# A change to a kernel

A Trainium2 kernel in raw Bass. Each change is traced through the code before it is run; then its result is given, and at the end why.

## The inputs

From the reference program:

~~~python
D_MODEL = 1024
BATCH = 1
SEQ = 256
DEPTH = 2
N_MIXERS = 2
POOL_WINDOWS = (2, 4, 8, 16)
N_POOL_GROUPS = len(POOL_WINDOWS)
POOL_GROUP_DIM = D_MODEL // N_POOL_GROUPS
HEAD_DIM = 64
N_HEADS = D_MODEL // HEAD_DIM
DIL_CONFIGS = ((128, 1), (512, 4), (2048, 16))
N_DIL_GROUPS = len(DIL_CONFIGS)
ATTN_WIDTH = N_HEADS * HEAD_DIM
QKV_WIDTH = N_DIL_GROUPS * 3 * ATTN_WIDTH
D_FF = 2816
MACARON_WEIGHT = 0.5
ALPHA = (2.0 * DEPTH) ** 0.25
BETA = (8.0 * DEPTH) ** -0.25
LN_EPS = 1e-5
MASK_VALUE = -1e30
CTX_LEN = 256
GRID_W = 64
EPS = 1e-6
N_MOD = 9
FNET_GROUPS = 4
FNET_GROUP_DIM = 128
FNET_DIM = FNET_GROUPS * FNET_GROUP_DIM
NA_HEADS = 8
NA_HEAD_DIM = 64
NA_DIM = NA_HEADS * NA_HEAD_DIM
NA_KH = 8
NA_KW = 16
AB_IN_DIM = FNET_DIM + 3 * NA_DIM
AB_OUT_DIM = FNET_DIM + NA_DIM
MLA_HEADS = 8
MLA_NOPE = 128
MLA_ROPE = 64
MLA_V = 128
MLA_Q_RANK = 384
MLA_KV_RANK = 128
MLA_IN_DIM = MLA_Q_RANK + MLA_KV_RANK + MLA_ROPE
ROPE_BASE = 10000.0
Q_BLOCK = 128
def setup_inputs(seed=0):
    out = dict(first_inputs(seed))
    for name, value in second_inputs(seed + 1).items():
        if name != "x":
            out[name + "_2"] = value
    return out
def setup_inputs(seed=0):
    import zlib
    import numpy as np
    out = dict(_drawn_inputs(seed))
    spreads = {}
    factors = {'norm_g_2': 8.0,
     'ab_rpb_2': 8.0,
     'mla_g_q_2': 8.0,
     'mla_g_kv_2': 24.094,
     'final_g_2': 7.884}
    for name, (base, spread) in spreads.items():
        noise = np.random.default_rng([zlib.crc32(name.encode()), seed]).standard_normal(out[name].shape)
        drawn = base * np.exp(spread * noise) if base else spread * noise
        out[name] = jnp.asarray(drawn.astype(out[name].dtype))
    for name, factor in factors.items():
        out[name] = (out[name] * factor).astype(out[name].dtype)
    return out
~~~

## The kernel

This version passes the check below. Parts that the changes do not touch are left out, as marked.

~~~python
from contextlib import ExitStack
import numpy as np
import concourse.bass as bass
from concourse import mybir
F32 = mybir.dt.float32
F32R = mybir.dt.float32r
ALU = mybir.AluOpType
ACT = mybir.ActivationFunctionType
AX_X = mybir.AxisListType.X
P = 128
S = 256
D = 1024
DC = D // P
F = 2816
FC = F // P
DEPTH = 2
# ... lines 17 to 22 left out
NA_HEADS = 8
# ... lines 24 to 29 left out
GRID_W = 64
GRID_H = S // GRID_W
RPB_H, RPB_W = 15, 31
UNIT = 2048
RAW_SLOTS = 4
SPLIT_SLOTS = 3
H_CHUNKS = 24
FAR = 1e32
class Engine:
    def __init__(self, sem):
        self.sem, self.count, self.queue, self.seen = sem, 0, [], {}
    def wait(self, *marks):
        for mark in marks:
            if isinstance(mark, list):
                self.wait(*mark)
            elif mark is not None and self.seen.get(mark[0].name, 0) < mark[1]:
                self.seen[mark[0].name] = mark[1]
                self.queue.append(lambda e, m=mark: e.wait_ge(m[0], m[1]))
    def run(self, op, *marks):
        self.wait(*marks)
        self.count += 1
        self.queue.append(lambda e: op(e).then_inc(self.sem, 1))
        return (self.sem, self.count)
    def quiet(self, op, *marks):
        self.wait(*marks)
        self.queue.append(op)
    def dma(self, out, in_, slot, *marks):
        self.wait(*marks)
        slot[1] += 16
        self.queue.append(lambda e: e.dma_start(out, in_).then_inc(slot[0], 16))
        return (slot[0], slot[1])
# ... lines 61 to 63 left out
def build_program(nc, a, out):
    with ExitStack() as ctx:
        place = [nc.sbuf_base + (-nc.sbuf_base) % 64]
        def at(name, shape, dtype, offset):
# ... lines 68 to 77 left out
        m["in_hi"] = sb("in_hi", [P, DC, 2 * S], F32R)
        m["in_lo"] = sb("in_lo", [P, DC, 2 * S], F32R)
# ... lines 80 to 84 left out
        m["hi"] = [sb(f"hi{i}", [P, UNIT], F32R) for i in range(SPLIT_SLOTS)]
        m["lo"] = [sb(f"lo{i}", [P, UNIT], F32R) for i in range(SPLIT_SLOTS)]
# ... lines 87 to 89 left out
        m["const"] = sb("const", [P, 2048])
        m["ident"] = sb("ident", [P, P])
        m["mean_w"] = sb("mean_w", [P, P])
        m["stat"] = sb("stat", [P, 4, 2 * S])
        m["cols"] = sb("cols", [P, 512])
# ... lines 95 to 98 left out
        m["rpb"] = sb("rpb", [NA_HEADS * RPB_H, P])
        m["ada_acc"] = sb("ada_acc", [P, 2, 512])
        m["ones"] = sb("ones", [P, 1])
        m["banks"] = [ctx.enter_context(nc.psum_tensor(f"bank{i}", [P, 512], F32)) for i in range(8)]
# ... lines 103 to 108 left out
        plan = []
        Program(nc, a, out, m, sems, plan, True).emit()
        program = Program(nc, a, out, m, sems, plan, False)
# ... lines 112 to 118 left out
class Program:
    def __init__(self, nc, a, out, m, sems, plan, dry):
        self.nc, self.a, self.out, self.m, self.plan, self.dry = nc, a, out, m, plan, dry
        self.pe, self.act, self.dve, self.pool, self.sync = (
            Engine(sems[n]) for n in ("pe", "act", "dve", "pool", "sync"))
        self.slot = {n: [sems[n], 0] for n in sems}
        self.loaded = self.at = self.split = self.taken = 0
        self.raw_landed, self.raw_read, self.hi_done, self.lo_done, self.used = {}, {}, {}, {}, {}
        self.next_bank, self.bank_free = 0, [None] * 8
        self.ada_halves = [(layer, n, half) for layer in range(DEPTH) for n in range(N_MOD * D // 512)
                           for half in range(2)]
        self.ada_period, self.ada_ticks = 3, 0
        self.ada_done, self.ada_summed, self.mod_ready = {}, None, [None] * DEPTH
        self.x_ready = [None] * (2 * DC)
        self.in_ready = []
        self.norm, self.norm_chunk_read = None, {}
        self.norm_added, self.norm_sum = {}, {}
        self.norming = None
        self.in_read = None
        self.h_read = None
        self.tmp_read = []
        self.stat_read = []
    def load_unit(self, i):
        parts = self.plan[i][0]
        for first, src in parts:
            n = src.shape[1] * src.shape[2]
# ... lines 145 to 150 stand in the diff
        before = self.used[j - SPLIT_SLOTS] if j >= SPLIT_SLOTS else None
        self.hi_done[j] = self.act.run(
            lambda e: e.activation(hi[:, 0:n], raw[:, 0:n], ACT.Copy), self.raw_landed[i], before)
        self.lo_done[j] = self.dve.run(
            lambda e: e.tensor_tensor(lo[:, 0:n], raw[:, 0:n], hi[:, 0:n].bitcast(F32), ALU.subtract),
            self.raw_landed[i], self.hi_done[j], before)
# ... lines 157 to 165 stand in the diff
                self.split_unit(self.at, self.split)
                self.split += 1
            self.at += 1
    def weights(self, src, parts=None, ahead=SPLIT_SLOTS):
        A, B = src.shape[1], src.shape[2]
        assert A * B <= UNIT and src.shape[0] == P
        j = self.taken
        self.taken += 1
        if self.dry:
            self.plan.append((parts or [(0, src)], A, B, None))
        else:
            self.split_until(j + ahead)
            self.pe.wait(self.hi_done[j], self.lo_done[j])
        s = j % SPLIT_SLOTS
        hi, lo = (self.m[k][s][:, 0:A * B].rearrange("p (a b) -> p a b", a=A) for k in ("hi", "lo"))
        return j, hi, lo
    def bank(self):
# ... lines 183 to 185 left out
        self.pe.wait(self.bank_free[b])
        self.bank_free[b] = "held"
# ... lines 188 to 191 left out
    def mm3(self, out, w, x, start, stop, mark=False):
# ... lines 193 to 195 left out
    def transpose(self, out, in_, mark=False):
        n = in_.shape[0]
        op = lambda e: e.transpose(out, in_, self.m["ident"][0:n, 0:n])
        return self.pe.run(op) if mark else self.pe.quiet(op)
    def project(self, w_dram, n_out, x, N, evacuate, backwards=False):
        K = w_dram.shape[0] // P
        view = w_dram.rearrange("(k p) n -> p k n", p=P)
        width = min(2 * P, n_out)
        for c0 in sorted(range(0, n_out, width), reverse=backwards):
            if self.norming and N == 2 * S:
                unit, hi, lo = self.weights(view[:, :, c0:c0 + width], ahead=SPLIT_SLOTS - 1)
                taken = self.start_product(unit, hi, lo)
            else:
                unit, hi, lo = self.weights(view[:, :, c0:c0 + width])
                taken = self.product(unit, hi, lo, width, K, x, N, self.advance if self.norming else None)
            for i, (b, ps, mark) in enumerate(taken):
                evacuate(c0 // P + i, b, ps, mark)
        return mark
    def project_gated(self, w_dram, layer, slot):
        x, x0, x1 = (self.stage_in(t0, n) for t0, n in ((0, 2 * S), (0, S), (S, S)))
        view = w_dram.rearrange("(k p) n -> p k n", p=P)
        residual = self.add_gated(layer, slot, (0, 1))
# ... lines 218 to 220 left out
        unit, hi, lo = self.weights(view[:, :, D - 2 * P:])
        for s in (0, 1):
            residual = self.add_gated(layer, slot, (s,))
# ... lines 224 to 233 left out
    def accumulate(self, hi, lo, taken, K, x, t0, n, midway=None):
# ... lines 235 to 245 left out
    def product(self, unit, hi, lo, width, K, x, N, midway=None):
        taken = self.open_banks(width)
        marks = self.accumulate(hi, lo, taken, K, x, 0, N, midway)
        self.used[unit] = marks[-1]
        return [(t[2], t[3], mark) for t, mark in zip(taken, marks)]
    def start_product(self, unit, hi, lo):
        taken = self.open_banks(2 * P)
        self.accumulate(hi, lo, taken, DC, self.stage_in(0, S), 0, S, self.advance)
        marks = self.accumulate(hi, lo, taken, DC, self.stage_in(S, S), S, S)
# ... lines 255 to 258 left out
        self.advance()
    def advance(self):
        if next(self.norming, "over") == "over":
            self.norming = None
    def stage_in(self, lo_t, n):
        hi, lo = self.m["in_hi"], self.m["in_lo"]
        streams = range(lo_t // S, (lo_t + n) // S)
        def chunk(k):
            ready = self.in_ready[k]
            self.pe.wait([ready[s] for s in streams] if isinstance(ready, dict) else ready)
# ... lines 269 to 336 stand in the diff
            return
        layer, n, half = self.ada_halves.pop(0)
        if self.dry:
            view = self.a["ada_w_2"][layer].rearrange("(k p) n -> p k n", p=P)
            src = view[:, 4 * half:4 * half + 4, 512 * n:512 * n + 512]
            self.plan.append(([(0, src)], 4, 512, (layer, n, half)))
        if half:
            self.ada_sum(layer, n)
    def ada_products(self, i, layer, n, half):
        m, acc = self.m, self.m["ada_acc"]
        raw = m["raw"][i % RAW_SLOTS][:, :].rearrange("p (k n) -> p k n", k=4)
        added = {c: self.ada_done.get((layer, n, 0)) for c in range(2)}
        for k in range(4):
            for c in range(2):
                o, w, factor = acc[:, c, :], raw[:, k, :], m["c_silu"][:, 4 * half + k, c:c + 1]
                if half == k == 0:
                    op = lambda e, o=o, w=w, f=factor: e.tensor_scalar(o, w, f, None, ALU.mult)
                else:
                    op = lambda e, o=o, w=w, f=factor: e.scalar_tensor_tensor(o, w, f, o, ALU.mult, ALU.add)
                mark = added[c] = self.dve.run(op, self.raw_landed[i], self.c_ready, self.ada_summed,
                                               added.get(c))
        self.raw_read[i] = self.ada_done[layer, n, half] = mark
    def ada_sum(self, layer, n):
        m, acc = self.m, self.m["ada_acc"]
        self.pe.wait(self.ada_done.get((layer, n, 1)), self.mean_ready)
        b, ps = self.bank()
        for j in range(4):
            for c in range(2):
                mark = self.mm(ps[:, 2 * j + c:2 * j + c + 1], acc[:, c, j * P:(j + 1) * P],
                               m["ones"][:, 0:1], mark=j == 3 and c == 1)
        self.ada_summed = mark
        bias = self.col[f"ada_b_2.{layer}"] + 4 * n
        bias = m["cols"][:, bias:bias + 4][:, :, None].broadcast_to([P, 4, 2])
        done = self.dve.run(lambda e: e.tensor_tensor(
# ... lines 371 to 377 stand in the diff
        gate, up = (w.rearrange("(k p) n -> p k n", p=P) for w in (w_gate, w_up))
        down = w_down.rearrange("(f p) n -> p f n", p=P)
        h_hi, h_lo = (m[k][:, :].rearrange("p (f t) -> p f t", t=N) for k in ("h_hi", "h_lo"))
        room = H_CHUNKS * S // N
        groups = [(0, FC)] if FC <= room else [(0, room), (room, FC)]
        gates = m["stat"]
        split_h = []
        for first, last in groups:
            h_ready = {}
            for f0 in range(first, last, 2):
                products = start(gate[:, :, 0:2 * P], up[:, :, 0:2 * P]) if start and f0 == 0 else []
                for w in (gate, up)[len(products):]:
                    if self.norming:
                        unit, hi, lo = self.weights(w[:, :, 0:2 * P], ahead=SPLIT_SLOTS - 1)
                        products.append(self.start_product(unit, hi, lo))
                        continue
                    unit, hi, lo = self.weights(w[:, :, f0 * P:f0 * P + 2 * P])
# ... lines 395 to 398 left out
                for f in (f0, f0 + 1):
# ... lines 400 to 402 left out
                    dh, dl = h_hi[:, f - first, :], h_lo[:, f - first, :]
                    slot_read = split_h[-2:-1] if len(split_h) > 1 else self.stat_read
                    silu = act.run(lambda e, s=s, g=g: e.activation(s, g[:, 0:N], ACT.Silu), g_mark,
                                   slot_read)
                    self.bank_free[bg] = silu
                    prod = dve.run(lambda e, s=s, u=u, o=h32: e.scalar_tensor_tensor(
                        o, s, 0.5, u[:, 0:N], ALU.mult, ALU.mult), silu, u_mark, slot_read)
                    self.bank_free[bu] = prod
                    hi_w = act.run(lambda e, o=dh, i=h32: e.activation(o, i, ACT.Copy), prod, self.h_read)
                    lo_w = dve.run(lambda e, o=dl, i=h32, h=dh: e.tensor_tensor(
                        o, i, h.bitcast(F32), ALU.subtract), hi_w, self.h_read)
                    split_h.append(lo_w)
                    h_ready[f] = [hi_w, lo_w]
                if extra and f0 == 4:
                    extra()
# ... lines 418 to 431 stand in the diff
                            mark = self.mm3(taken[d][1][:, 0:N],
                                            (hi[:, f - f0, d * P:d * P + P], lo[:, f - f0, d * P:d * P + P]),
                                            (h_hi[:, f - first, :], h_lo[:, f - first, :]),
                                            f == first, f == last - 1, mark=f == f1 - 1)
                        if f1 == last:
# ... lines 437 to 443 stand in the diff
                         for i, (f0, f1) in enumerate(parts)]
                for s in (0, 1):
                    taken = [self.bank(), self.bank()]
                    for (f0, f1), (unit, hi, lo) in zip(parts, units):
                        for d in range(2):
                            for f in range(f0, f1):
                                mark = self.mm3(
                                    taken[d][1][:, 0:S],
                                    (hi[:, f - f0, d * P:d * P + P], lo[:, f - f0, d * P:d * P + P]),
                                    [h[:, f - first, s * S:s * S + S] for h in (h_hi, h_lo)],
                                    f == first, f == last - 1, mark=f == f1 - 1)
                            if f1 == last:
                                b, ps = taken[d]
                                self.bank_free[b] = residual(by_stream + d, ps, mark, True, (s,))
                        if s == 1:
                            self.used[unit] = mark
                            if f0 == parts[0][0]:
# ... lines 461 to 463 left out
    def add_scaled(self, t0):
        def residual(d, ps, mark, last=True):
            x = self.m["x"][:, d, t0:t0 + S]
            done = self.dve.run(lambda e: e.scalar_tensor_tensor(
                x, x, ALPHA, ps[:, 0:S], ALU.mult, ALU.add), mark, self.x_ready[d])
            self.x_ready[d] = done
            self.feed_norm(d)
            return done
        return residual
    def add_gated(self, layer, slot, streams):
        def residual(d, ps, mark, last=True, part=streams):
            for s in part:
                x = self.m["x"][:, d, s * S:s * S + S]
                gate = self.m["mod"][:, layer, slot * DC + d, s:s + 1]
                p = ps[:, (s - part[0]) * S:(s - part[0] + 1) * S]
                done = self.dve.run(lambda e, x=x, g=gate, p=p: e.scalar_tensor_tensor(
# ... lines 480 to 487 left out
    def feed_norm(self, d, streams=(0,)):
        m, act, dve = self.m, self.act, self.dve
        kind, all_streams, _ = self.norm
        t0, N = streams[0] * S, S * len(streams)
# ... lines 492 to 502 left out
        elif d:
            total = tmp[:, 0, S:2 * S]
            first = x[:, 0, :] if d == 1 else total
# ... lines 506 to 513 left out
    def mean_of(self, stream, total):
        b, ps = self.bank()
        self.pe.wait(self.norm_added[stream], self.mean_ready)
        mark = self.mm(ps[:, 0:S], self.m["mean_w"][:, :], total, mark=True)
        self.norm_sum[stream] = (b, ps, mark)
        self.norm_chunk_read = {}
    def inv_root(self, b, ps, N, mark, factor, eps, silu_next=False, t0=0, meanwhile=None):
# ... lines 521 to 524 left out
        self.bank_free[b] = var
# ... lines 526 to 534 left out
    def layer_norm(self, index, permuted=False, split=True, meanwhile=None):
# ... lines 536 to 539 left out
        b, ps, mark = self.norm_sum[0]
        b2, ps2 = self.bank()
        step = 2
        for r0 in range(0, DC, step):
            r = slice(r0, r0 + step)
            mean = ps[:, 0:S][:, None, :].broadcast_to([P, step, S])
# ... lines 546 to 548 left out
            pe.wait(sq)
# ... lines 550 to 552 left out
        self.bank_free[b] = sub
# ... lines 554 to 558 left out
        low_parts = []
        for d in range(DC):
# ... lines 561 to 570 left out
            high = None
            if split:
                high = act.run(lambda e, hi=hi, c=c_, g=gain, b=bias: e.activation(
# ... lines 574 to 589 left out
        self.stat_read = [normed]
        self.tmp_read = [full, high, normed]
# ... lines 592 to 603 left out
    def rms_chunks(self, layer, shift, s, chunks, ready, *marks):
        m, act, dve = self.m, self.act, self.dve
        tmp = m["tmp"][:, :].rearrange("p (d t) -> p d t", d=DC)
        tok = slice(s * S, s * S + S)
        y = m["stat"][:, 1, tok]
        high = {}
# ... lines 610 to 614 left out
        for d in chunks:
            x, o, hi = (v[:, d, tok] for v in (m["x"], tmp, m["in_hi"]))
            g, sh = m["gain"][:, d, s:s + 1], m["mod"][:, layer, shift * DC + d, s:s + 1]
            scaled = dve.run(lambda e, o=o, x=x, g=g: e.scalar_tensor_tensor(
# ... lines 619 to 625 left out
    def rms_both(self, layer, i, shift, scale):
# ... lines 627 to 631 left out
        b, ps, mark0 = self.norm_sum[0]
# ... lines 633 to 635 left out
        self.in_ready = ready
# ... lines 637 to 639 left out
        b, ps, mark1 = self.norm_sum[1]
# ... lines 641 to 643 left out
        done = self.rms_chunks(layer, shift, 1, range(DC), ready, root1, mark1)
        self.stat_read = self.tmp_read = [done]
    def rms_mod(self, layer, i, shift, scale, s=0, silu_next=True):
        gained = self.rms_gain(layer, i, scale)
        b, ps, mark = self.norm_sum[s]
        y, root = self.inv_root(b, ps, S, mark, 1.0, RMS_EPS, silu_next=silu_next, t0=s * S)
        if not isinstance(self.in_ready[0], dict):
            self.in_ready = [{} for _ in range(DC)]
        done = self.rms_chunks(layer, shift, s, range(DC), self.in_ready, root, mark, gained)
        self.stat_read = self.tmp_read = [done]
    def pool_mixer(self):
        m, act, dve, pe, a = self.m, self.act, self.dve, self.pe, self.a
        PAD, W = 8, S + 16
        padded = m["tmp"][:, 0:DC * W].rearrange("p (d t) -> p d t", d=DC)
        sums = m["tmp"][:, DC * W:DC * W + 4 * W].rearrange("p (i d t) -> p i d t", i=2, d=2)
# ... lines 659 to 679 stand in the diff
                step = dve.run(lambda e, d=dst, s=src, n=n, h=half: e.tensor_tensor(
                    d, s[:, :, 0:n], s[:, :, h:h + n], ALU.add), step, u_ready[2 * g + 1])
                src, half = sums[:, i % 2], half * 2
# ... lines 683 to 698 stand in the diff
        for e_ in reversed(range(DC)):
            g, j = e_ // 2, (e_ % 2) * P
            pe.wait(mixed_ready[g])
            b, ps = self.bank()
            for c in range(2):
                k = 2 * g + c
                mark = self.mm3(ps[:, 0:S], (whi[:, k, j:j + P], wlo[:, k, j:j + P]),
                                (h_hi[:, k, :], h_lo[:, k, :]), c == 0, c == 1, mark=c == 1)
            t = m["stat"][:, 2 + e_ % 2, 0:S]
            scale = m["cols"][:, self.col["pool_scale"] + e_:][:, 0:1]
            hi, lo = h_hi[:, DC + e_, :], h_lo[:, DC + e_, :]
            scaled = act.run(lambda e, t=t, ps=ps, s=scale: e.activation(t, ps[:, 0:S], ACT.Copy, scale=s),
                             mark, prev[0], y_ready.get(e_ + 2), self.cols_ready)
            self.bank_free[b] = scaled
            high = act.run(lambda e, hi=hi, t=t: e.activation(hi, t, ACT.Copy), scaled)
            y_ready[e_] = dve.run(lambda e, lo=lo, t=t, hi=hi: e.tensor_tensor(
                lo, t, hi.bitcast(F32), ALU.subtract), high)
        self.used[unit] = mark
        self.stat_read = [y_ready[0]]
        residual = self.add_scaled(0)
        def add(d, b, ps, mark):
            self.bank_free[b] = residual(d, ps, mark)
        def y(k):
            pe.wait(y_ready[k])
            return h_hi[:, DC + k, :], h_lo[:, DC + k, :]
        self.h_read = self.project(a["pool_w_out"][0], D, y, S, add)
    def attend(self, items):
# ... lines 726 to 729 left out
        for step in range(n_items + 2):
            if step < n_items:
# ... lines 732 to 738 left out
                if it["bias"]:
                    ready = it["bias"](p, ps, [s["scores"], slot_free])
                    self.bank_free[b] = ready
                    src = p
                else:
                    ready, src = s["scores"], ps[:, 0:n]
# ... lines 745 to 751 left out
            if 1 <= step <= n_items:
# ... lines 753 to 757 left out
                pe.wait(s["exp"])
# ... lines 759 to 765 left out
            if step >= 2:
# ... lines 767 to 769 left out
                total, inv = (m["soft"][:, i, (step - 2) % 4:(step - 2) % 4 + 1] for i in (2, 3))
                b, ps = self.bank()
                pe.wait(s["back"], it.get("ready"))
# ... lines 773 to 777 left out
                done = dve.run(lambda e, o=it["o"], ps=ps, w=it["width"], inv=inv: e.tensor_scalar(
# ... lines 779 to 781 left out
    def turn_rows(self, rows, n_tiles, chunk0, n_chunks, ready):
        m, act, dve, pe = self.m, self.act, self.dve, self.pe
        N = n_tiles * P
        pe.wait(ready)
        marks = []
        for c in range(n_chunks):
# ... lines 788 to 792 left out
            high = act.run(lambda e, hi=hi, ps=ps: e.activation(hi, ps[:, 0:N], ACT.Copy), mark,
                           self.in_read)
            low = dve.run(lambda e, lo=lo, ps=ps, hi=hi: e.tensor_tensor(
# ... lines 796 to 798 left out
        self.tmp_read = [mark]
        return marks
    def value_rows(self, w_dram, x, n_tiles, dst):
# ... lines 802 to 805 left out
        done = []
        for c0 in range(0, n, width):
            unit, hi, lo = self.weights(view[:, :, c0:c0 + width])
            for t in range(n_tiles):
                b, ps = self.bank()
                for k in range(K):
                    xh, xl = x(k)
                    tok = slice(t * P, (t + 1) * P)
# ... lines 814 to 823 left out
    def dilated_mixer(self):
# ... lines 825 to 830 left out
        rows = m["tmp"][:, 0:2048].rearrange("p (t n) -> p t n", t=2)
# ... lines 832 to 834 left out
        for hq in range(HEADS // 4):
# ... lines 836 to 841 left out
            for g in range(DIL_GROUPS):
                for which, dst, factor in ((0, qT, HEAD ** -0.5), (1, kT, 1.0)):
                    def keep(c, b, ps, mark, g=g, dst=dst, factor=factor):
                        done = act.run(lambda e: e.activation(dst[:, g, c, :], ps[:, 0:S], ACT.Copy,
                                                              scale=factor), mark, self.h_read)
                        self.bank_free[b] = done
                        ready.append(done)
# ... lines 849 to 855 left out
            pe.wait(*ready)
            for h in range(4):
                for t in range(2):
# ... lines 859 to 873 left out
                    items.append(dict(
# ... lines 875 to 877 left out
                        o=rows[:, t, (hq * 4 + h) * HEAD:(hq * 4 + h + 1) * HEAD]))
            done, summed[hq % 2] = self.attend(items)
            self.tmp_read = [summed[hq % 2]]
        self.h_read = summed[(HEADS // 4 - 1) % 2]
        turned = self.turn_rows(lambda t: rows[:, t, :], 2, 0, DC, done)
        residual = self.add_scaled(0)
        tmp = m["stat"]
        def add(d, b, ps, mark):
            t = tmp[:, d % 2, 0:S]
            natural = ps[:, 0:S].rearrange("p (a b c) -> p c b a", a=4, b=4)
            copied = act.run(lambda e: e.activation(t.rearrange("p (c b a) -> p c b a", a=4, b=4), natural,
                                                    ACT.Copy), mark, self.x_ready[max(d - 2, 0)],
                             self.stat_read)
            self.bank_free[b] = copied
            residual(d, t, copied)
        self.in_ready = turned
        self.in_read = self.project(a["attn_w_out"][0], D, self.stage_in(0, S), S, add)
# ... lines 895 to 906 stand in the diff
    def na_bias_loads(self):
        bias = self.m["work"][:, 8192:8192 + 4096].rearrange("p (h t n) -> p h t n", h=NA_HEADS, t=2)
        self.na_bias, scratch, free = bias, self.a["scratch"], self.h_read
        self.sync.wait(self.rpb_stored)
        for h in range(NA_HEADS):
            for qr in range(GRID_H):
                row = h * RPB_H + RPB_H // 2 - qr
                src = bass.AP(scratch.tensor, row * GRID_W * P + GRID_W - 1,
                              [[P - 1, GRID_W], [GRID_W * P, GRID_H], [1, GRID_W]])
                p0 = (qr % 2) * GRID_W
                dst = bias[p0:p0 + GRID_W, h, qr // 2, :].rearrange("p (r c) -> p r c", r=GRID_H)
                self.na_bias_landed = self.sync.dma(dst, src, self.slot["bias"], free)
# ... lines 919 to 926 left out
    def fourier_na_mixer(self, layer):
        m, act, dve, pe, a = self.m, self.act, self.dve, self.pe, self.a
        w_in = a["ab_w_in_2"][0]
        N = 2 * S
# ... lines 931 to 935 left out
        def keeper(name, dst, factor=1.0):
            def keep(c, b, ps, mark):
                ready[name] = act.run(lambda e: e.activation(dst[:, c, :], ps[:, 0:N], ACT.Copy,
                                                             scale=factor), mark, self.h_read)
                self.bank_free[b] = ready[name]
# ... lines 941 to 945 left out
        pe.wait(ready["u"], self.const_tables)
# ... lines 947 to 957 left out
        v_done, self.in_read = self.value_rows(w_in[:, 1536:2048], x, 4, lambda t: v[:, t, :])
        next(bias_loads)
        turned = []
        pe.wait(spec_ready)
        for g in range(4):
# ... lines 963 to 968 left out
            high = act.run(lambda e, hi=hi, ps=ps: e.activation(hi, ps[:, 0:N], ACT.Copy), mark, self.in_read)
            low = dve.run(lambda e, lo=lo, ps=ps, hi=hi: e.tensor_tensor(
# ... lines 971 to 973 left out
        self.tmp_read = [mark]
        self.mask_na_bias()
        rows = m["tmp"][:, 0:2048].rearrange("p (t n) -> p t n", t=4)
        pe.wait(ready["q"], ready["k"], v_done)
# ... lines 978 to 993 left out
        done, summed = self.attend(items)
        self.h_read = summed
        turned += self.turn_rows(lambda t: rows[:, t, :], 4, 4, 4, done)
        self.in_ready = turned
        self.project_gated(a["ab_w_out_2"][0], layer, 5)
    def mla_mixer(self, layer):
        m, act, dve, pe, a = self.m, self.act, self.dve, self.pe, self.a
        N = 2 * S
# ... lines 1002 to 1005 left out
        tmp, work = m["tmp"], m["work"]
# ... lines 1007 to 1034 left out
        self.in_read = self.project(w_in[:, 512:576], 64, xk, N, keep_kr)
        pe.wait(ready["kr"], tables)
        b1, both = self.bank()
# ... lines 1038 to 1040 left out
        r0 = dve.run(lambda e: e.tensor_tensor(spare[:, 0:S], other[:, 0:S], sin, ALU.mult), m2, h_free, tables)
        self.bank_free[b2] = r0
        r1 = dve.run(lambda e: e.tensor_copy(kr[:, S:N], both[:, S:N]), m1, m2)
        r2 = dve.run(lambda e: e.tensor_tensor(kr[:, 0:S], both[:, 0:S], cos, ALU.mult))
        self.bank_free[b1] = r2
        kr_done = dve.run(lambda e: e.tensor_tensor(kr[:, 0:S], kr[:, 0:S], spare[:, 0:S], ALU.add), r0, r2)
        sq = m["tmp"][:, 1536:2560]
        def latent_norm(chunks, n, width, gain, his, los, marks):
            b, ps = self.bank()
            for d, c in enumerate(chunks):
                q = work[:, 7680 + d * n:7680 + (d + 1) * n]
                s = act.run(lambda e, q=q, c=c: e.activation(q, c, ACT.Square), marks[d], h_free)
                pe.wait(s)
# ... lines 1054 to 1065 left out
        kv_ready, mark = latent_norm([ckv], N, P, self.col["mla_g_kv_2"], [ckv_hi], [ckv_lo], [ready["kv"]])
        h_free = [h_free, mark]
        q_ready, mark = latent_norm([cq[:, c, :] for c in range(3)], S, Q_RANK, self.col["mla_g_q_2"],
                                    [cq_hi[:, c, :] for c in range(3)], [cq_lo[:, c, :] for c in range(3)],
                                    [ready[c] for c in range(3)])
        self.h_read = [h_free, mark]
        w_uq = a["mla_w_uq_2"][0].rearrange("(k p) n -> p k n", p=P)
        pe.wait(q_ready)
        for j in range(MLA_HEADS // 2):
            cols = w_uq[:, :, j * 384:(j + 1) * 384]
# ... lines 1076 to 1078 left out
            for part in range(3):
# ... lines 1080 to 1088 left out
                else:
# ... lines 1090 to 1092 left out
                    pe.wait(c1)
# ... lines 1094 to 1101 left out
        unit, hi, lo = self.weights(a["mla_w_uk_2"][0].rearrange("(k p) n -> p k n", p=P))
        pe.wait(kv_ready)
# ... lines 1104 to 1110 left out
        v_done, mark = self.value_rows(a["mla_w_uv_2"][0], lambda k: (ckv_hi, ckv_lo), 4,
                                       lambda t: v[:, t, :])
        self.tmp_read = [mark, kv_ready, q_ready]
        rows = m["tmp"][:, 0:2048].rearrange("p (t n) -> p t n", t=2)
        pe.wait(q_done, kn_done, v_done, kr_done)
# ... lines 1116 to 1127 left out
        done, summed = self.attend(items)
        self.h_read = summed
        turned = self.turn_rows(lambda t: rows[:, t, :], 2, 0, DC, done)
        residual = self.add_gated(layer, 5, (0,))
        def add(d, b, ps, mark):
            self.bank_free[b] = residual(d, ps, mark)
        self.in_ready = turned
        self.in_read = self.project(a["mla_w_o_2"][0], D, self.stage_in(0, S), S, add)
    def finish(self):
        m, dve, act, pe = self.m, self.dve, self.act, self.pe
        b, ps, mark = self.norm_sum[0]
        y, root = self.inv_root(b, ps, S, mark, 1.0, RMS_EPS)
        g0 = self.col["final_g_2"]
        rows = m["work"][:, 0:2048].rearrange("p (t n) -> p t n", t=2)
        out = self.out.rearrange("b (t p) d -> p (b t) d", p=P)
        for d in range(DC):
            x, g = m["x"][:, d, 0:S], m["cols"][:, g0 + d:g0 + d + 1]
            n = dve.run(lambda e, x=x, g=g: e.scalar_tensor_tensor(x, x, g, y, ALU.mult, ALU.mult), root)
            pe.wait(n)
# ... lines 1147 to 1149 left out
            o = rows[:, :, d * P:(d + 1) * P]
            done = act.run(lambda e, o=o, ps=ps: e.activation(
                o, ps[:, 0:S].rearrange("p (t n) -> p t n", t=2), ACT.Copy), mark, self.h_read)
            self.bank_free[b] = done
        self.sync.wait(self.sync.dma(out, rows, self.slot["out"], done))
    def emit(self):
        a = self.a
        self.setup()
        both = (0, 1)
        for i in range(DEPTH):
            w = [a[f"ffn1_w_{k}"][i] for k in ("gate", "up", "down")]
            extra = None
            if i == 0:
# ... lines 1163 to 1179 stand in the diff
        for layer in range(DEPTH):
            last = layer == DEPTH - 1
            w = [a[f"ffn_w_{k}_2"][layer, 0] for k in ("gate", "up", "down")]
            self.norm_of("rms", both, self.rms_both(layer, 1, 3, 4))
            self.ffn(*w, 2 * S, self.add_gated(layer, 2, both),
                     start=self.first_products if layer == 0 else None)
            if last:
                self.norm_of("rms")
                self.mla_mixer(layer)
                self.rms_mod(layer, 2, 6, 7)
                self.norm_of("rms")
            else:
                self.norm_of("rms", both, self.rms_both(layer, 2, 6, 7))
                self.fourier_na_mixer(layer)
                self.const_read = [self.h_read, self.dve_mark()]
# ... lines 1195 to 1199 left out
    def first_context_norm(self):
# ... lines 1201 to 1206 left out
    def first_products(self, gate, up):
        norm = self.norm
        latents, context = self.stage_in(0, S), self.stage_in(S, S)
        units, banks, products = [], [], []
# ... lines 1211 to 1220 left out
        for (unit, hi, lo), taken in zip(units, banks):
# ... lines 1222 to 1229 left out
def tables():
# ... lines 1231 to 1234 left out
        lo, hi = np.clip(t - w // 2, 0, S), np.clip(t + w // 2, 0, S)
# ... lines 1236 to 1240 left out
    d0 = np.where(dist <= 64, dist, FAR)
# ... lines 1242 to 1245 left out
        tiles.append(np.concatenate([d0[r], d1[r, r], d2[r, r]], axis=1))
# ... lines 1247 to 1252 left out
    col = t % GRID_W
# ... lines 1254 to 1257 left out
    inv = (10000.0 ** (-np.arange(0, 32, 2, dtype=f32) / f32(32))).astype(f32)
# ... lines 1259 to 1282 left out
def build(nc, shapes):
# ... lines 1284 to 1286 left out
    a["scratch"] = nc.dram_tensor("rpb_rows", (NA_HEADS * RPB_H, GRID_W, P), F32, kind="Internal").ap()
# ... lines 1288 to 1304 left out
~~~

## The check

Each version is built for the chip and then run in the instruction-level simulator with its race detector on. The run must end, and the outputs must be finite and agree with the reference within bounds. A version can fail by a data race, a semaphore race, a deadlock, NaN or inf, wrong values, a read of memory that it has not written, or a refusal by the build. The simulator fills memory that was never written with NaN and refuses most reads of bytes that still belong to an earlier tile. The race detector takes semaphore waits and drains, with what follows from them, as order. Queue order serves between TensorE's matmuls and transposes, except in the row-tile case below; on another engine it does not order a compute instruction's write after an earlier compute instruction's read, whatever the distance. It also counts as data races, when nothing orders them, two engines on one PSUM bank and 32-partition quadrant, reads included; two matmuls from different row tiles of one tiling mode into one bank and quadrant; and two Pool instructions in which different Q7 cores both read or both write the same 16 partitions, the cores being counted from each operand's start partition. A wait on an engine's compute instruction covers its earlier compute instructions. Most reads of SBUF or PSUM bytes last written under another tensor's name are refused, padding included.

## Change 1, to the kernel above

~~~diff
--- before.py
+++ after.py
@@ -145,6 +145,10 @@
             dst = self.m["raw"][i % RAW_SLOTS][:, first:first + n].rearrange("p (a b) -> p a b", b=src.shape[2])
             self.raw_landed[i] = self.sync.dma(dst, src, self.slot[f"raw{i % RAW_SLOTS}"],
                                                self.raw_read.get(i - RAW_SLOTS))
+    def load_until(self, end):
+        while self.loaded < min(end, len(self.plan)):
+            self.load_unit(self.loaded)
+            self.loaded += 1
     def split_unit(self, i, j):
         n, s = self.plan[i][1] * self.plan[i][2], j % SPLIT_SLOTS
         raw, hi, lo = self.m["raw"][i % RAW_SLOTS], self.m["hi"][s], self.m["lo"][s]
@@ -157,9 +161,7 @@
         self.raw_read[i] = [self.hi_done[j], self.lo_done[j]]
     def split_until(self, end):
         while not self.dry and self.split < end and self.at < len(self.plan):
-            while self.loaded < min(self.at + RAW_SLOTS, len(self.plan)):
-                self.load_unit(self.loaded)
-                self.loaded += 1
+            self.load_until(self.at + RAW_SLOTS)
             if self.plan[self.at][3]:
                 self.ada_products(self.at, *self.plan[self.at][3])
             else:
@@ -269,68 +271,70 @@
             return hi[:, k, lo_t:lo_t + n], lo[:, k, lo_t:lo_t + n]
         return chunk
     def setup(self):
-        m, a, act, dve, pe, sync, pool = self.m, self.a, self.act, self.dve, self.pe, self.sync, self.pool
+        m, a, dve, pe, sync = self.m, self.a, self.dve, self.pe, self.sync
         tok = m["tmp"][:, :].rearrange("p (s t d) -> p s t d", s=2, t=2)
+        x_in = sync.dma(tok[:, 0, :, :], a["x"].rearrange("b (t p) d -> p (b t) d", p=P), self.slot["tokens"])
         consts = sync.dma(m["ident"][:, :], a["k_ident"], self.slot["consts"])
-        x_in = sync.dma(tok[:, 0, :, :], a["x"].rearrange("b (t p) d -> p (b t) d", p=P), self.slot["tokens"])
-        mean = dve.run(lambda e: e.memset(m["mean_w"][:, :], 1.0 / D))
-        mean = dve.run(lambda e: e.memset(m["ones"][:, :], 1.0))
-        rows = m["work"]
-        plan = [
+        self.load_until(RAW_SLOTS)
+        self.row_plan = [
             [(0, "ln_gain", 48), (48, "ln_bias", 48)],
             [(0, "norm_g_2", 48), (48, "pool_scale", 8), (56, "final_g_2", 8), (64, "mla_g_q_2", 3),
              (67, "mla_g_kv_2", 1), (68, "c_2", 8), (76, "c_ctx_2", 8)],
             [(0, "ada_b_2.0", 72)],
             [(0, "ada_b_2.1", 72)],
         ]
-        n_rows, landed = [], None
-        for g, parts in enumerate(plan):
+        self.col = {}
+        for g, parts in enumerate(self.row_plan):
             for r0, name, n in parts:
-                src = a[name]
-                landed = act.dma(rows[r0:r0 + n, g * P:(g + 1) * P], src, self.slot["rows"])
-            n_rows.append(r0 + n)
-        self.context_landed = act.dma(tok[:, 1, :, :], a["ctx_2"].rearrange("b (t p) d -> p (b t) d", p=P),
-                                      self.slot["context"])
-        self.const_tables = act.dma(m["const"][:, :], a["k_block1"], self.slot["table"])
+                self.rows_landed = sync.dma(m["stat"][r0:r0 + n, 3, g * P:(g + 1) * P], a[name],
+                                            self.slot["rows"])
+                self.col[name] = g * P + r0
+        self.context_landed = sync.dma(tok[:, 1, :, :], a["ctx_2"].rearrange("b (t p) d -> p (b t) d", p=P),
+                                       self.slot["context"])
+        self.const_tables = sync.dma(m["const"][:, :], a["k_block1"], self.slot["table"])
+        dve.run(lambda e: e.memset(m["ones"][:, :], 1.0))
+        self.mean_ready = dve.run(lambda e: e.memset(m["mean_w"][:, :], 1.0 / D))
+        self.rpb_zero = dve.run(lambda e: e.memset(m["rpb"][:, :], 0.0))
         pe.wait(consts)
         self.transpose_in(tok[:, 0], x_in, 0)
-        pe.wait(landed)
-        self.col = {}
+    def columns(self):
+        m, act, pe = self.m, self.act, self.pe
+        pe.wait(self.rows_landed)
         b, ps = self.bank()
-        for g, n in enumerate(n_rows):
-            mark = self.transpose(ps[:, g * P:g * P + n], rows[0:n, g * P:(g + 1) * P], mark=g == 3)
-            for r0, name, k in plan[g]:
-                self.col[name] = g * P + r0
-        read = act.run(lambda e: e.activation(m["cols"][:, 0:96], ps[:, 0:96], ACT.Copy), mark)
-        read = act.run(lambda e: e.activation(m["cols"][:, 128:212], ps[:, 128:212], ACT.Copy))
-        for g in (2, 3):
-            read = act.run(lambda e, g=g: e.activation(
-                m["cols"][:, g * P:g * P + 72], ps[:, g * P:g * P + 72], ACT.Copy))
-        self.bank_free[b] = read
-        self.cols_ready = read
+        sizes = [parts[-1][0] + parts[-1][2] for parts in self.row_plan]
+        for g, n in enumerate(sizes):
+            mark = self.transpose(ps[:, g * P:g * P + n], m["stat"][0:n, 3, g * P:(g + 1) * P], mark=g == 3)
+        for g, n in enumerate(sizes):
+            read = act.run(lambda e, g=g, n=n: e.activation(
+                m["cols"][:, g * P:g * P + n], ps[:, g * P:g * P + n], ACT.Copy), mark)
+        self.bank_free[b] = self.cols_ready = read
+        self.stat_read = [mark]
         c0 = self.col["c_2"]
         c_view = m["cols"][:, c0:c0 + 16].rearrange("p (v d) -> p d v", v=2)
         self.c_ready = act.run(lambda e: e.activation(m["c_silu"][:, :, :], c_view, ACT.Silu), read)
-        self.load_rpb()
-        self.mean_ready = mean
-        self.h_read = mark
+    def first_gate(self, gate, up):
+        products = [self.product(*self.weights(gate), 2 * P, DC, self.stage_in(0, S), S)]
+        self.columns()
+        return products
     def transpose_in(self, tok, landed, stream):
-        m, t0 = self.m, stream * S
+        m, t0, low_parts = self.m, stream * S, []
         self.pe.wait(landed)
         for d in range(DC):
             b, ps = self.bank()
             for t in range(2):
                 mark = self.transpose(ps[:, t * P:(t + 1) * P], tok[:, t, d * P:(d + 1) * P], mark=t == 1)
-            x = m["x"][:, d, t0:t0 + S]
+            x, hi, lo = (m[k][:, d, t0:t0 + S] for k in ("x", "in_hi", "in_lo"))
             done = self.dve.run(lambda e, x=x, ps=ps: e.tensor_copy(x, ps[:, 0:S]), mark)
             self.bank_free[b] = self.x_ready[stream * DC + d] = done
             if stream == 0:
-                self.in_ready.append(self.split_act(d, t0, x, done))
+                high = self.act.run(lambda e, hi=hi, x=x: e.activation(hi, x, ACT.Copy), done)
+                low_parts.append(lambda lo=lo, x=x, hi=hi, high=high: self.in_ready.append(
+                    self.dve.run(lambda e: e.tensor_tensor(lo, x, hi.bitcast(F32), ALU.subtract), high)))
+                if d:
+                    low_parts[d - 1]()
+        if low_parts:
+            low_parts[-1]()
         self.tmp_read = self.tmp_read + [mark]
-    def split_act(self, d, t0, x, mark, n=S):
-        hi, lo = (self.m[k][:, d, t0:t0 + n] for k in ("in_hi", "in_lo"))
-        h = self.act.run(lambda e: e.activation(hi, x, ACT.Copy), mark, self.in_read)
-        return self.dve.run(lambda e: e.tensor_tensor(lo, x, hi.bitcast(F32), ALU.subtract), h)
     def ada_tick(self):
         self.ada_ticks += 1
         if not self.ada_halves or self.ada_ticks % self.ada_period:
@@ -371,7 +375,7 @@
             m["mod"][:, layer, 4 * n:4 * n + 4, :], ps[:, 0:8].rearrange("p (j c) -> p j c", c=2), bias,
             ALU.add), mark, self.cols_ready)
         self.bank_free[b] = self.mod_ready[layer] = done
-    def ffn(self, w_gate, w_up, w_down, N, residual, extra=None, before_down=None,
+    def ffn(self, w_gate, w_up, w_down, N, residual, extra=None, in_down=None,
             start=None):
         m, act, dve, pe = self.m, self.act, self.dve, self.pe
         x = self.stage_in(0, N)
@@ -418,14 +422,14 @@
             self.stat_read = split_h[-1:]
             if last == FC:
                 act.quiet(lambda e: e.preload_act_table_set("natural_log_exp_and_others"))
-            if before_down:
-                before_down()
             parts = [(f, min(f + 8, last)) for f in range(first, last, 8)]
             by_stream = DC - 2 if N == 2 * S and last == FC else DC
             for d0 in range(0, by_stream, 2):
                 taken = [self.bank(), self.bank()]
                 for f0, f1 in parts:
                     unit, hi, lo = self.weights(down[:, f0:f1, d0 * P:d0 * P + 2 * P])
+                    if in_down and d0 == 0 and f0 == first:
+                        in_down()
                     for d in range(2):
                         for f in range(f0, f1):
                             pe.wait(*h_ready[f])
@@ -437,7 +441,8 @@
                             b, ps = taken[d]
                             self.bank_free[b] = residual(d0 + d, ps, mark, last == FC)
                     self.used[unit] = mark
-                    self.ada_tick()
+                    if d0 < DC - 2:
+                        self.ada_tick()
             if by_stream < DC:
                 parts = [(first, last - 7), (last - 7, last)]
                 units = [self.weights(down[:, f0:f1, by_stream * P:], ahead=SPLIT_SLOTS - i)
@@ -659,21 +664,13 @@
         mean = m["work"][:, 0:0 + 2 * S]
         zero = dve.run(lambda e: e.memset(padded[:, :, 0:PAD], 0.0), self.tmp_read)
         zero = dve.run(lambda e: e.memset(padded[:, :, PAD + S:], 0.0))
-        u_ready = {}
-        def keep(d, b, ps, mark):
-            u_ready[d] = act.run(lambda e: e.activation(padded[:, d, PAD:PAD + S], ps[:, 0:S], ACT.Copy),
-                                 mark, self.tmp_read)
-            self.bank_free[b] = u_ready[d]
-        self.in_read = self.project(a["pool_w_in"][0], D, self.stage_in(0, S), S, keep, True)
+        u_ready, mixed_ready = {}, {}
         h_hi, h_lo = (m[k][:, :].rearrange("p (f t) -> p f t", t=S) for k in ("h_hi", "h_lo"))
         inverse = m["const"][:, 0:4 * S].rearrange("p (g t) -> p g t", g=4)
-        mixed_ready = {}
         prev = [self.stat_read, self.stat_read]
-        for g in reversed(range(4)):
+        def window(g):
             stat = m["stat"][:, g % 2, :].rearrange("p (d t) -> p d t", d=2)
-            src, half = padded[:, 2 * g:2 * g + 2, :], 1
-            n = W
-            step = zero
+            src, half, n, step = padded[:, 2 * g:2 * g + 2, :], 1, W, zero
             for i in range(g + 1):
                 n -= half
                 dst = sums[:, i % 2, :, 0:n]
@@ -683,16 +680,25 @@
             first = PAD - half // 2
             inv = inverse[:, g, :][:, None, :].broadcast_to([P, 2, S])
             u = padded[:, 2 * g:2 * g + 2, PAD:PAD + S]
-            step = dve.run(lambda e, s=src, f=first, inv=inv, o=stat: e.tensor_tensor(
-                o, s[:, :, f:f + S], inv, ALU.mult), step, self.const_tables, prev[g % 2])
-            step = dve.run(lambda e, u=u, o=stat: e.tensor_tensor(o, o, u, ALU.subtract), step)
+            step = dve.run(lambda e: e.tensor_tensor(stat, src[:, :, first:first + S], inv, ALU.mult),
+                           step, self.const_tables, prev[g % 2])
+            step = dve.run(lambda e: e.tensor_tensor(stat, stat, u, ALU.subtract), step)
             hi, lo = h_hi[:, 2 * g:2 * g + 2, :], h_lo[:, 2 * g:2 * g + 2, :]
-            high = act.run(lambda e, hi=hi, i=stat: e.activation(hi, i, ACT.Copy), step, self.h_read)
-            low = dve.run(lambda e, lo=lo, hi=hi, i=stat: e.tensor_tensor(
-                lo, i, hi.bitcast(F32), ALU.subtract), high, self.h_read)
+            high = act.run(lambda e: e.activation(hi, stat, ACT.Copy), step, self.h_read)
+            low = dve.run(lambda e: e.tensor_tensor(lo, stat, hi.bitcast(F32), ALU.subtract), high,
+                          self.h_read)
             prev[g % 2] = [high, low]
             mixed_ready[g] = low
-        self.tmp_read = [step]
+            return step
+        def keep(d, b, ps, mark):
+            u_ready[d] = act.run(lambda e: e.activation(padded[:, d, PAD:PAD + S], ps[:, 0:S], ACT.Copy),
+                                 mark, self.tmp_read)
+            self.bank_free[b] = u_ready[d]
+            if d % 2:
+                windowed.append(window(d // 2))
+        windowed = []
+        self.in_read = self.project(a["pool_w_in"][0], D, self.stage_in(0, S), S, keep, True)
+        self.tmp_read = windowed[-1:]
         view = a["pool_w_group"][0].rearrange("g (c p) e -> p (g c) e", p=P)
         unit, whi, wlo = self.weights(view)
         y_ready = {}
@@ -895,12 +901,11 @@
         self.stat_read = [self.x_ready[DC - 1]]
     def load_rpb(self):
         pad = self.m["rpb"]
-        zero = self.dve.run(lambda e: e.memset(pad[:, :], 0.0))
         src = self.a["ab_rpb_2"][0].rearrange("h r c -> (h r) c")
         first = GRID_W - 1 - (RPB_W // 2)
-        got = self.act.dma(pad[:, first:first + RPB_W], src, self.slot["rpb"], zero)
+        got = self.sync.dma(pad[:, first:first + RPB_W], src, self.slot["rpb"], self.rpb_zero)
         copies = pad[:, None, :].broadcast_to([NA_HEADS * RPB_H, GRID_W, P])
-        self.rpb_stored = self.act.dma(self.a["scratch"], copies, self.slot["rpb"], got)
+        self.rpb_stored = self.sync.dma(self.a["scratch"], copies, self.slot["rpb"], got)
     def load_mixer_tables(self):
         self.const_tables = self.sync.dma(self.m["const"][:, 0:1792], self.a["k_mixer"],
                                           self.slot["table"], self.const_read)
@@ -1163,17 +1168,18 @@
                 tok = self.m["tmp"][:, 2048:4096].rearrange("p (t d) -> p t d", t=2)
                 extra = lambda: self.transpose_in(tok, self.context_landed, 1)
             self.norm_of("ln")
-            self.ffn(*w, S, self.add_scaled(0), extra=extra)
+            self.ffn(*w, S, self.add_scaled(0), extra=extra, start=self.first_gate if i == 0 else None)
             self.layer_norm(i * 3, permuted=i == 1)
             if i == 0:
                 self.pool_mixer()
             else:
+                self.load_rpb()
                 self.dilated_mixer()
                 self.const_read = self.dve_mark()
             self.layer_norm(i * 3 + 1)
             w = [a[f"ffn2_w_{k}"][i] for k in ("gate", "up", "down")]
             self.ffn(*w, S, self.add_scaled(0),
-                     before_down=self.first_context_norm if i == DEPTH - 1 else None)
+                     in_down=self.first_context_norm if i == DEPTH - 1 else None)
             if i < DEPTH - 1:
                 self.layer_norm(i * 3 + 2)
         self.ada_period = 2
~~~

### Trace

1. Hunks in order.
- a, b: `load_until` is factored out of `split_until`; `raw` slots, `raw*` semaphores.
- c: `setup` moves all DMAs to `sync`, preloads `RAW_SLOTS` units, lands rows in `stat[:, 3]`, memsets `rpb`. `columns`, `first_gate` are new; `self.h_read = mark` goes. `transpose_in` inlines `split_act` with deferred low parts.
- d, e, f: `before_down` becomes `in_down`, called after the first down `weights`; `ada_tick` is skipped for `d0 == 6`.
- g, h: `pool_mixer` windows become `window(g)`, called from `keep` on odd `d`; `padded`, `sums`, `stat[:, g % 2]`, `h_hi`, `h_lo`, `u_ready`, `mixed_ready`.
- i: `load_rpb` DMAs move to `sync` and wait on `rpb_zero`.
- j: `start=self.first_gate` for `i == 0`; `load_rpb` is called before `dilated_mixer`.

2. `load_until`. In the dry pass `setup` runs first with `plan` empty, so `min(4, 0) = 0` loads nothing. In the real pass units 0 to 3 load with `raw_read.get(i - 4)` = None. The first `split_until` calls `load_until(0 + 4)` with `loaded == 4` and adds nothing; at `at = 1` unit 4 waits on `raw_read[0]` as before. The sequence of loads is unchanged.

3. Row DMAs. `stat` is [128, 4, 512]; `stat[:, 3, g*128:(g+1)*128]` for g = 3 ends at 512. `sizes` = 96, 84, 72, 72, equal to the old copies 0:96, 128:212 and 72 each. Eleven DMAs share `slot["rows"]`; `rows_landed` is the last mark, 11 × 16 = 176, so the wait needs all of them. Do later writes of `stat` overrun the transposes? `columns` sets `self.stat_read = [mark]`, and `slot_read` is `self.stat_read` for the first two chunks. Chunk 2 waits `split_h[-2:-1]`, the low part of chunk 0, which follows that wait. Lines 400 to 402, which pick the `stat` slot, are left out; any slot is covered this way.

4. `first_gate`. `self.weights(gate)` returns `(j, hi, lo)`, matching `product(unit, hi, lo, width, ...)`. It returns one product, so `(gate, up)[1:]` runs `up` alone. `columns` takes one more bank while the two gate banks are held; with two for `up` that is 5 of 8. The four transposes write one bank and the ScalarE copies wait on the `g == 3` mark. `cols_ready` and `c_ready` are set at f0 = 0. An ada plan entry is appended only in `ada_tick`, after gate, up and more, and `weights(gate)` splits to `0 + 3`, three split units. So `ada_products` meets `c_ready` defined. The dropped `h_read = mark` guarded rows in `work`, which no longer holds them.

5. `transpose_in`. d = 0: copy x0, high0. d = 1: copy x1, high1, low0. d = 7: low6, then `low_parts[-1]()` gives low7. `in_ready` gets eight marks in order 0 to 7. Low d reads `x`, written on VectorE by `done`; it waits `high`, which waited `done`. The dropped `self.in_read` wait is None during `setup`, and stream 1 does no split.

6. `load_rpb`. The memset is in `setup`; the first DMA waits `rpb_zero`; the second waits `got` (rpb = 16) before issue, then marks 32. `na_bias_loads` waits `rpb_stored` on `sync`, emitted later, in block 2. No cycle: `rpb_zero` is the third VectorE instruction.

7. `ada_tick`. There are 2 × 18 × 2 = 72 halves. Each S-wide ffn loses the three ticks of `d0 = 6`, twelve in block 1, four halves at period 3. Whether enough halves finish before `mod` is first read depends on another tick call, which is left out (lines 395 to 398). `in_down` moves `first_context_norm` one `weights` call later, with two banks held; its body is left out.

8. `pool_mixer`, order of `keep`. `project(..., keep, True)` has `width = 256` and `sorted(range(0, 1024, 256), reverse=True)` = 768, 512, 256, 0. Inside, `evacuate(c0 // P + i, ...)` with i = 0, 1. So d runs 6, 7, 4, 5, 2, 3, 0, 1. Does `window(g)` find `u_ready[2 * g + 1]`? At d = 7, `u_ready[7]` has just been set, g = 3. Its mark is ScalarE's later instruction, so it covers chunk 6 as well. Windows run 3, 2, 1, 0, the old order. `windowed` is bound before `project` is called.

9. Closures in `window`. `src`, `first`, `inv`, `stat`, `u`, `hi`, `lo` are locals of one call. `src` is rebound only in the loop, before the multiply's lambda is made, so it holds the last sum. For g = 3: i = 0 to 3, `half` ends at 16, `first = 8 - 8 = 0`, `src = sums[:, 1]`. For g = 0: `half = 2`, `first = 7`, `src = sums[:, 0]`. These match the old defaults.

10. `sums` between windows, all on VectorE. Window 3 reads `sums[:, 0]` at i = 3 and `sums[:, 1]` in the multiply. Window 2 at i = 0 writes `sums[:, 0]`, waiting only `zero` and `u_ready[5]`. Queue order does not order this write after the reads, so a wait chain is needed. In window 3 the subtract waits `step` (the multiply, which waited the i = 3 add), and `low` waits `high`, which waited the subtract. These waits stand on VectorE's queue ahead of window 2, so all of window 3's `sums` reads are complete. The same chain holds for windows 2 to 1 and 1 to 0.

11. New interleaving on ScalarE: keep6, keep7, high3, keep4, keep5, high2, and on. high3 waits VectorE's subtract, which waits keep7, already issued; keep4 waits a TensorE mark. TensorE's product for c0 = 512 needs `hi_done` and `lo_done` of its unit. `weights` emits `split_until(j + 3)` ahead of its waits, and every wait refers to a mark emitted earlier, so no cycle forms. Splits for later units now queue behind window work, which only delays them.

12. Memory in the interleave. keep4 writes `padded[:, 4, 8:264]` while window 3 reads chunks 6 and 7, disjoint bytes. `sums` starts at 8 × 272 = 2176, past `padded`. `stat[:, 1]` is written by window 3 after `prev[1] = self.stat_read`, and by window 1 after `[high, low]` of window 3. Do the products still running read `stat`, `h_hi` or `h_lo`? They read `in_hi`, `in_lo`, `hi`, `lo`. `self.advance()` serves a pending norm, but likely none is pending here. `high` and `low` wait `self.h_read`. `self.tmp_read = windowed[-1:]` is window 0's subtract, the old `[step]`, assigned after all `keep` calls have used the old value. `mixed_ready` has all four keys before `pe.wait(mixed_ready[g])`.

13. Neighbours and legality. `sync` may issue every moved DMA; all are plain copies without cast in the printed lines. The transposes from `stat[0:n]` start at partition 0 as before. The `mean_ready` mark is the `mean_w` memset, which follows the `ones` memset and covers it. `layer_norm` reads `cols` after `cols_ready` exists.

14. No printed line yields a fault. The ada count of step 7 rests on unseen lines and stays open. The riskiest new access is the write of `stat` by the first ffn after the transposes read `stat[:, 3]`, closed by `self.stat_read = [mark]`; next is the `sums` reuse, closed by `low` waiting `high`. The forecast is a pass.

Verdict before the run: it passes the check (chance of passing: 72 in 100).

### Result

The version passed the check.

## Why change 1 passed

A near version failed with a data race:

~~~text
PsumBankConflict: PSUM bank conflict (core 0): Activation READ(bank0) and the earlier DVE READ(bank0) both use PSUM bank 0, partitions 0-31, and nothing orders them: the earlier instruction is DVE instruction #4 and engine Activation is only synchronized with DVE instructions through #0.
Prior Instruction I-4275 : DVE TensorCopy wait:S[pe_done]>=1 out=[dt.float32@x_49_set:[[4096, 128], [1, 256]]] in=[dt.float32@bank0_set:[[512, 128], [1, 256]]]  update:S[dve_done]++1
[cut]
~~~

From that version to this one:

~~~diff
--- before.py
+++ after.py
@@ -318,5 +318,5 @@
         return products
     def transpose_in(self, tok, landed, stream):
-        m, t0 = self.m, stream * S
+        m, t0, low_parts = self.m, stream * S, []
         self.pe.wait(landed)
         for d in range(DC):
@@ -325,13 +325,14 @@
                 mark = self.transpose(ps[:, t * P:(t + 1) * P], tok[:, t, d * P:(d + 1) * P], mark=t == 1)
             x, hi, lo = (m[k][:, d, t0:t0 + S] for k in ("x", "in_hi", "in_lo"))
-            high = None
+            done = self.dve.run(lambda e, x=x, ps=ps: e.tensor_copy(x, ps[:, 0:S]), mark)
+            self.bank_free[b] = self.x_ready[stream * DC + d] = done
             if stream == 0:
-                high = self.act.run(lambda e, hi=hi, ps=ps: e.activation(hi, ps[:, 0:S], ACT.Copy), mark)
-            done = self.dve.run(lambda e, x=x, ps=ps: e.tensor_copy(x, ps[:, 0:S]), mark)
-            self.bank_free[b] = [high, done]
-            self.x_ready[stream * DC + d] = done
-            if stream == 0:
-                self.in_ready.append(self.dve.run(lambda e, lo=lo, x=x, hi=hi: e.tensor_tensor(
-                    lo, x, hi.bitcast(F32), ALU.subtract), high, done))
+                high = self.act.run(lambda e, hi=hi, x=x: e.activation(hi, x, ACT.Copy), done)
+                low_parts.append(lambda lo=lo, x=x, hi=hi, high=high: self.in_ready.append(
+                    self.dve.run(lambda e: e.tensor_tensor(lo, x, hi.bitcast(F32), ALU.subtract), high)))
+                if d:
+                    low_parts[d - 1]()
+        if low_parts:
+            low_parts[-1]()
         self.tmp_read = self.tmp_read + [mark]
     def ada_tick(self):
~~~

The most exposed place is `transpose_in`, where each PSUM bank of stream 0's transposed tokens feeds both `x` and `in_hi`. The Trainium skill, page "PSUM — Partial Sum Buffer", states the rule: two engines on one bank and 32-partition quadrant at once collide, reads against reads included. The message applies the same rule.

In the near version `activation(hi, ps[:, 0:S], ACT.Copy), mark` and `tensor_copy(x, ps[:, 0:S]), mark` both read the bank, and each waits only for TensorE. The message names that pair. I-4275 is the `TensorCopy` from `bank0` into `x` with `wait:S[pe_done]>=1`, DVE instruction #4, after the three memsets of `setup`. Activation is synchronized with DVE only through #0.

Here `activation(hi, x, ACT.Copy), done` reads the SBUF copy after `done`. VectorE is then the bank's only reader, so `bank_free[b] = done` releases it correctly. The removed `split_act` had the same protection: it read `x` after `done`. The deferred subtract waits on `high`, which covers `done`, and `in_ready` still fills in order 0 to 7.

The other new reuse, rows in `stat[:, 3]`, is closed by `self.stat_read = [mark]`. A run on the chip: not run.

The trace in hindsight. Step 5 holds the deciding fact, `high` waiting on `done`, but uses it only for the read of `x` and never asks which engines read the bank. Step 14 therefore ranked `stat[:, 3]` and `sums` first and omitted `transpose_in`, where the near version failed.

The counts hold: 11 DMAs give 176, 72 halves, 12 ticks or four halves, and `sums` at 2176.

Step 7 rested on left-out lines for the ada ticks and `first_context_norm`; the pass settles both for the simulator. Step 12 dismissed a pending norm by guess, and step 3 relied on unseen slot lines but covered every slot.

To carry over. When a change rewrites how a PSUM bank is evacuated into two destinations, list every engine that reads the bank. A second engine that reads the same 32-partition quadrant of it must either be ordered after the first reader, by waits or drains with what follows from them, or read the SBUF copy, and the bank's release mark must cover every reader.
